# Gate projection of the second block: high and low weight halves packed into one stationary operand, with the low rows added back after evacuation

A Trainium2 kernel in raw Bass, reviewed for correctness before it was run.

## The reference

~~~python
import jax, jax.numpy as jnp
from jax import lax
import numpy as np
D_MODEL = 1024
BATCH = 1
SEQ = 1024
DEPTH = 1
D_CONV = D_MODEL
CONV_A_WIDTH = 31
D_RNN = 1536
N_RNN_HEADS = 16
RNN_HEAD_DIM = D_RNN // N_RNN_HEADS
CONV_B_WIDTH = 4
LRU_C = 8.0
D_FF = 4 * D_MODEL
EPS = 1e-6
SPLITS = (D_CONV, D_CONV, D_RNN, D_RNN, D_MODEL, D_MODEL)
D_IN = sum(SPLITS)
def rms_norm(x, g):
    xf = x.astype(jnp.float32)
    y = xf * lax.rsqrt(jnp.mean(xf * xf, axis=-1, keepdims=True) + EPS)
    return (y * g.astype(jnp.float32)).astype(x.dtype)
def layer_norm(x, g, b):
    xf = x.astype(jnp.float32)
    mu = jnp.mean(xf, axis=-1, keepdims=True)
    xc = xf - mu
    y = xc * lax.rsqrt(jnp.mean(xc * xc, axis=-1, keepdims=True) + EPS)
    return (y * g.astype(jnp.float32) + b.astype(jnp.float32)).astype(x.dtype)
def causal_depthwise_conv(u, w, b):
    k = w.shape[0]
    y = lax.conv_general_dilated(
        u, w[:, None, :].astype(u.dtype), window_strides=(1,), padding=[(k - 1, 0)],
        dimension_numbers=("NWC", "WIO", "NWC"), feature_group_count=u.shape[-1])
    return y + b
def block_diag_linear(x, w, b):
    bsz, s, c = x.shape
    xh = x.reshape(bsz, s, N_RNN_HEADS, RNN_HEAD_DIM)
    y = jnp.einsum("bshi,hij->bshj", xh, w).reshape(bsz, s, c)
    return y + b
def rg_lru(x, w_a, b_a, w_x, b_x, lam):
    s = x.shape[1]
    r = jax.nn.sigmoid(block_diag_linear(x, w_a, b_a).astype(jnp.float32))
    i = jax.nn.sigmoid(block_diag_linear(x, w_x, b_x).astype(jnp.float32))
    log_a = -LRU_C * r * jax.nn.softplus(-lam.astype(jnp.float32))
    a = jnp.exp(log_a)
    mult = jnp.sqrt(-jnp.expm1(2.0 * log_a))
    is_start = (jnp.arange(s) == 0)[None, :, None]
    mult = jnp.where(is_start, 1.0, mult)
    bterm = mult * i * x.astype(jnp.float32)
    def combine(left, right):
        a_l, b_l = left
        a_r, b_r = right
        return a_r * a_l, a_r * b_l + b_r
    _, h = lax.associative_scan(combine, (a, bterm), axis=1)
    return h.astype(x.dtype)
def first_inputs(seed: int = 0) -> dict:
    key = jax.random.key(seed)
    ks = jax.random.split(key, 32)
    f32 = jnp.float32
    L = DEPTH
    def nrm(k, shape, scale):
        return jax.random.normal(k, shape, f32) * scale
    x = jax.random.normal(ks[0], (BATCH, SEQ, D_MODEL), f32)
    g_mix = 1.0 + nrm(ks[1], (L, D_MODEL), 0.02)
    w_in = nrm(ks[2], (L, D_MODEL, D_IN), D_MODEL ** -0.5)
    b_in = nrm(ks[3], (L, D_IN), 0.02)
    conv_a_w = nrm(ks[4], (L, CONV_A_WIDTH, D_CONV), CONV_A_WIDTH ** -0.5)
    conv_a_b = nrm(ks[5], (L, D_CONV), 0.02)
    ln_g = 1.0 + nrm(ks[6], (L, D_CONV), 0.02)
    ln_b = nrm(ks[7], (L, D_CONV), 0.02)
    w_a_out = nrm(ks[8], (L, D_CONV, D_MODEL), D_CONV ** -0.5)
    conv_b_w = nrm(ks[9], (L, CONV_B_WIDTH, D_RNN), CONV_B_WIDTH ** -0.5)
    conv_b_b = nrm(ks[10], (L, D_RNN), 0.02)
    w_rg_a = nrm(ks[11], (L, N_RNN_HEADS, RNN_HEAD_DIM, RNN_HEAD_DIM), RNN_HEAD_DIM ** -0.5)
    b_rg_a = nrm(ks[12], (L, D_RNN), 0.02)
    w_rg_x = nrm(ks[13], (L, N_RNN_HEADS, RNN_HEAD_DIM, RNN_HEAD_DIM), RNN_HEAD_DIM ** -0.5)
    b_rg_x = nrm(ks[14], (L, D_RNN), 0.02)
    a0 = jax.random.uniform(ks[15], (L, D_RNN), f32, 0.9, 0.999)
    s0 = a0 ** (1.0 / LRU_C)
    lam = jnp.log(s0) - jnp.log1p(-s0)
    w_b_out = nrm(ks[16], (L, D_RNN, D_MODEL), D_RNN ** -0.5)
    w_o = nrm(ks[17], (L, D_MODEL, D_MODEL), D_MODEL ** -0.5)
    g_mlp = 1.0 + nrm(ks[18], (L, D_MODEL), 0.02)
    w_1 = nrm(ks[19], (L, D_MODEL, D_FF), D_MODEL ** -0.5)
    w_2 = nrm(ks[20], (L, D_FF, D_MODEL), D_FF ** -0.5)
    g_final = 1.0 + nrm(ks[21], (D_MODEL,), 0.02)
    return {"x": x, "g_mix": g_mix, "w_in": w_in, "b_in": b_in,
            "conv_a_w": conv_a_w, "conv_a_b": conv_a_b, "ln_g": ln_g, "ln_b": ln_b,
            "w_a_out": w_a_out, "conv_b_w": conv_b_w, "conv_b_b": conv_b_b,
            "w_rg_a": w_rg_a, "b_rg_a": b_rg_a, "w_rg_x": w_rg_x, "b_rg_x": b_rg_x,
            "lam": lam, "w_b_out": w_b_out, "w_o": w_o, "g_mlp": g_mlp,
            "w_1": w_1, "w_2": w_2, "g_final": g_final}
def first_block(x, g_mix, w_in, b_in, conv_a_w, conv_a_b, ln_g, ln_b, w_a_out,
              conv_b_w, conv_b_b, w_rg_a, b_rg_a, w_rg_x, b_rg_x, lam, w_b_out,
              w_o, g_mlp, w_1, w_2, g_final):
    cuts = np.cumsum(SPLITS)[:-1].tolist()
    for l in range(DEPTH):
        h = rms_norm(x, g_mix[l])
        z = jnp.einsum("bsd,de->bse", h, w_in[l]) + b_in[l]
        va, ga, xb, gb, sa, sb = jnp.split(z, cuts, axis=-1)
        u = va * jax.nn.sigmoid(ga)
        u = causal_depthwise_conv(u, conv_a_w[l], conv_a_b[l])
        u = jax.nn.silu(layer_norm(u, ln_g[l], ln_b[l]))
        y_a = jnp.einsum("bsc,cd->bsd", u, w_a_out[l])
        v = causal_depthwise_conv(xb, conv_b_w[l], conv_b_b[l])
        v = rg_lru(v, w_rg_a[l], b_rg_a[l], w_rg_x[l], b_rg_x[l], lam[l])
        y_b = jnp.einsum("bsc,cd->bsd", v * jax.nn.gelu(gb), w_b_out[l])
        m = jax.nn.sigmoid(sa) * y_a + jax.nn.sigmoid(sb) * y_b
        x = x + jnp.einsum("bsd,de->bse", m, w_o[l])
        h = rms_norm(x, g_mlp[l])
        f = jnp.square(jax.nn.relu(jnp.einsum("bsd,df->bsf", h, w_1[l])))
        x = x + jnp.einsum("bsf,fd->bsd", f, w_2[l])
    return rms_norm(x, g_final)
CHUNK = 64
GROUP_W = 512
N_GROUPS = 3
D_MIX = N_GROUPS * GROUP_W
H_A = 4
DH_A = GROUP_W // H_A
CONV_K = 4
POOL_WINDOWS = (2, 4, 8, 16)
N_POOL = len(POOL_WINDOWS)
DC_B = GROUP_W // N_POOL
H_C = 4
DH_C = GROUP_W // H_C
N_MEM = 256
_SIZES = (2 * GROUP_W, GROUP_W, GROUP_W, GROUP_W, 2 * H_A, GROUP_W, GROUP_W, GROUP_W, GROUP_W)
N_IN = sum(_SIZES)
_OFFS = tuple(int(v) for v in np.cumsum(_SIZES)[:-1])
def rmsnorm(x, g):
    xf = x.astype(jnp.float32)
    y = xf * lax.rsqrt(jnp.mean(xf * xf, axis=-1, keepdims=True) + EPS)
    return (y * g.astype(jnp.float32)).astype(x.dtype)
def causal_dwconv(x, w, b):
    S = x.shape[1]
    xp = jnp.pad(x, ((0, 0), (CONV_K - 1, 0), (0, 0)))
    return b + sum(xp[:, j:j + S] * w[j] for j in range(CONV_K))
def mlstm_chunkwise(q, k, v, ig, logf):
    B, S, H, D = q.shape
    NC, L = S // CHUNK, CHUNK
    to_c = lambda a: a.reshape(B, NC, L, H, D).transpose(0, 3, 1, 2, 4)
    q, k, v = to_c(q), to_c(k), to_c(v)
    ig = ig.reshape(B, NC, L, H).transpose(0, 3, 1, 2)
    logf = logf.reshape(B, NC, L, H).transpose(0, 3, 1, 2)
    b = jnp.cumsum(logf, axis=-1)
    bL = b[..., -1]
    g = bL[..., None] - b + ig
    gmax = jnp.max(g, axis=-1)
    w = jnp.exp(g - gmax[..., None])
    kv_loc = jnp.einsum('bhcld,bhcle->bhcde', k * w[..., None], v)
    n_loc = jnp.einsum('bhcld,bhcl->bhcd', k, w)
    def step(carry, inp):
        C, n, m = carry
        kv_c, n_c, bL_c, gmax_c = inp
        m_new = jnp.maximum(bL_c + m, gmax_c)
        a = jnp.exp(bL_c + m - m_new)
        bc = jnp.exp(gmax_c - m_new)
        C_new = a[..., None, None] * C + bc[..., None, None] * kv_c
        n_new = a[..., None] * n + bc[..., None] * n_c
        return (C_new, n_new, m_new), (C, n, m)
    init = (jnp.zeros((B, H, D, D), jnp.float32), jnp.zeros((B, H, D), jnp.float32),
            jnp.zeros((B, H), jnp.float32))
    mv = lambda a: jnp.moveaxis(a, 2, 0)
    _, (C_prev, n_prev, m_prev) = lax.scan(step, init, (mv(kv_loc), mv(n_loc), mv(bL), mv(gmax)))
    C_prev = jnp.moveaxis(C_prev, 0, 2)
    n_prev = jnp.moveaxis(n_prev, 0, 2)
    m_prev = jnp.moveaxis(m_prev, 0, 2)
    causal = jnp.tril(jnp.ones((L, L), dtype=bool))
    dmat = jnp.where(causal, b[..., :, None] - b[..., None, :] + ig[..., None, :], -jnp.inf)
    inter = b + m_prev[..., None]
    m_t = jnp.maximum(inter, jnp.max(dmat, axis=-1))
    s = jnp.einsum('bhcld,bhcsd->bhcls', q, k) * jnp.exp(dmat - m_t[..., None])
    a_t = jnp.exp(inter - m_t)
    num = a_t[..., None] * jnp.einsum('bhcld,bhcde->bhcle', q, C_prev) + jnp.einsum('bhcls,bhcse->bhcle', s, v)
    den = a_t * jnp.einsum('bhcld,bhcd->bhcl', q, n_prev) + jnp.sum(s, axis=-1)
    h = num / jnp.maximum(jnp.abs(den), jnp.exp(-m_t))[..., None]
    return h.transpose(0, 2, 3, 1, 4).reshape(B, S, H, D)
def mlstm_branch(qk_raw, v, o, ig, fg, conv_w, conv_b, norm_g):
    B, S, _ = v.shape
    f32 = jnp.float32
    qk = jax.nn.silu(causal_dwconv(qk_raw, conv_w, conv_b))
    q, k = jnp.split(qk, 2, axis=-1)
    q = q.astype(f32).reshape(B, S, H_A, DH_A)
    k = k.astype(f32).reshape(B, S, H_A, DH_A) * (DH_A ** -0.5)
    vh = v.astype(f32).reshape(B, S, H_A, DH_A)
    h = mlstm_chunkwise(q, k, vh, ig.astype(f32), jax.nn.log_sigmoid(fg.astype(f32)))
    h = jax.nn.sigmoid(o.astype(f32)).reshape(B, S, H_A, DH_A) * h
    h = h * lax.rsqrt(jnp.mean(h * h, axis=-1, keepdims=True) + EPS)
    h = h * norm_g.astype(f32).reshape(H_A, DH_A)
    return h.reshape(B, S, GROUP_W).astype(v.dtype)
def pool_branch(u, w, scale):
    B, S, _ = u.shape
    uf = u.astype(jnp.float32).reshape(B, S, N_POOL, DC_B)
    cs = jnp.cumsum(uf, axis=1)
    t1 = jnp.arange(1, S + 1, dtype=jnp.float32)
    pooled = []
    for gi, win in enumerate(POOL_WINDOWS):
        c = cs[:, :, gi]
        lo = jnp.pad(c, ((0, 0), (win, 0), (0, 0)))[:, :S]
        cnt = jnp.minimum(t1, float(win))[None, :, None]
        pooled.append((c - lo) / cnt)
    p = (jnp.stack(pooled, axis=2) - uf).astype(u.dtype)
    y = jnp.einsum('bsgc,gcd->bsgd', p, w).reshape(B, S, GROUP_W)
    return y * scale
def mem_attn_branch(qc, mem, mem_norm_g, w_kv):
    B, S, _ = qc.shape
    mn = rmsnorm(mem, mem_norm_g)
    kv = mn @ w_kv
    km, vm = jnp.split(kv, 2, axis=-1)
    km = km.reshape(B, N_MEM, H_C, DH_C)
    vm = vm.reshape(B, N_MEM, H_C, DH_C)
    q = qc.reshape(B, S, H_C, DH_C)
    s = jnp.einsum('bshd,bmhd->bhsm', q, km).astype(jnp.float32) * (DH_C ** -0.5)
    p = jax.nn.softmax(s, axis=-1).astype(vm.dtype)
    return jnp.einsum('bhsm,bmhd->bshd', p, vm).reshape(B, S, GROUP_W)
def second_inputs(seed: int = 0) -> dict:
    key = jax.random.key(seed)
    ks = jax.random.split(key, 16)
    nrm = jax.random.normal
    f32 = jnp.float32
    x = nrm(ks[0], (BATCH, SEQ, D_MODEL), f32)
    mem = nrm(ks[1], (BATCH, N_MEM, D_MODEL), f32)
    norm_g = 1.0 + 0.1 * nrm(ks[2], (DEPTH, D_MODEL), f32)
    w_in = nrm(ks[3], (DEPTH, D_MODEL, N_IN), f32) * D_MODEL ** -0.5
    b_i = 0.1 * nrm(ks[4], (DEPTH, H_A), f32)
    b_f = jnp.linspace(3.0, 6.0, H_A, dtype=f32)[None, :] + 0.1 * nrm(ks[5], (DEPTH, H_A), f32)
    b_gates = jnp.concatenate([b_i, b_f], axis=-1)
    conv_w = nrm(ks[6], (DEPTH, CONV_K, 2 * GROUP_W), f32) * CONV_K ** -0.5
    conv_b = 0.02 * nrm(ks[7], (DEPTH, 2 * GROUP_W), f32)
    mlstm_norm_g = 1.0 + 0.1 * nrm(ks[8], (DEPTH, GROUP_W), f32)
    pool_w = nrm(ks[9], (DEPTH, N_POOL, DC_B, DC_B), f32) * DC_B ** -0.5
    pool_scale = 1.0 + 0.1 * nrm(ks[10], (DEPTH, GROUP_W), f32)
    mem_norm_g = 1.0 + 0.1 * nrm(ks[11], (DEPTH, D_MODEL), f32)
    w_mem_kv = nrm(ks[12], (DEPTH, D_MODEL, 2 * GROUP_W), f32) * D_MODEL ** -0.5
    w_out = nrm(ks[13], (DEPTH, D_MIX, D_MODEL), f32) * D_MIX ** -0.5
    final_norm_g = 1.0 + 0.1 * nrm(ks[14], (D_MODEL,), f32)
    return {"x": x, "mem": mem, "norm_g": norm_g, "w_in": w_in, "b_gates": b_gates,
            "conv_w": conv_w, "conv_b": conv_b, "mlstm_norm_g": mlstm_norm_g,
            "pool_w": pool_w, "pool_scale": pool_scale, "mem_norm_g": mem_norm_g,
            "w_mem_kv": w_mem_kv, "w_out": w_out, "final_norm_g": final_norm_g}
def second_block(x, mem, norm_g, w_in, b_gates, conv_w, conv_b, mlstm_norm_g, pool_w, pool_scale,
              mem_norm_g, w_mem_kv, w_out, final_norm_g):
    for l in range(DEPTH):
        h = rmsnorm(x, norm_g[l])
        proj = h @ w_in[l]
        qk_raw, v, o, z_a, gates, u, z_b, qc, z_c = jnp.split(proj, _OFFS, axis=-1)
        gates = gates + b_gates[l]
        ig, fg = gates[..., :H_A], gates[..., H_A:]
        y_a = mlstm_branch(qk_raw, v, o, ig, fg, conv_w[l], conv_b[l], mlstm_norm_g[l]) * jax.nn.silu(z_a)
        y_b = pool_branch(u, pool_w[l], pool_scale[l]) * jax.nn.silu(z_b)
        y_c = mem_attn_branch(qc, mem, mem_norm_g[l], w_mem_kv[l]) * jax.nn.silu(z_c)
        x = x + jnp.concatenate([y_a, y_b, y_c], axis=-1) @ w_out[l]
    return rmsnorm(x, final_norm_g)
def setup_inputs(seed=0):
    out = dict(first_inputs(seed))
    for name, value in second_inputs(seed + 1).items():
        if name != "x":
            out[name + "_2"] = value
    return out
def reference(
    x, g_mix, w_in, b_in, conv_a_w, conv_a_b, ln_g, ln_b, w_a_out, conv_b_w, conv_b_b, w_rg_a,
    b_rg_a, w_rg_x, b_rg_x, lam, w_b_out, w_o, g_mlp, w_1, w_2, g_final, mem_2, norm_g_2,
    w_in_2, b_gates_2, conv_w_2, conv_b_2, mlstm_norm_g_2, pool_w_2, pool_scale_2, mem_norm_g_2,
    w_mem_kv_2, w_out_2, final_norm_g_2,
):
    x = first_block(
        x, g_mix, w_in, b_in, conv_a_w, conv_a_b, ln_g, ln_b, w_a_out, conv_b_w, conv_b_b,
        w_rg_a, b_rg_a, w_rg_x, b_rg_x, lam, w_b_out, w_o, g_mlp, w_1, w_2, g_final,
    )
    return second_block(
        x, mem_2, norm_g_2, w_in_2, b_gates_2, conv_w_2, conv_b_2, mlstm_norm_g_2, pool_w_2,
        pool_scale_2, mem_norm_g_2, w_mem_kv_2, w_out_2, final_norm_g_2,
    )
_drawn_inputs = setup_inputs
def setup_inputs(seed=0):
    import zlib
    import numpy as np
    out = dict(_drawn_inputs(seed))
    spreads = {}
    factors = {'g_mix': 4.681,
     'conv_a_b': 3.622,
     'ln_g': 16.255,
     'ln_b': 26.858,
     'b_rg_a': 8.0,
     'b_rg_x': 8.0,
     'g_mlp': 3.041,
     'conv_b_2': 40.015,
     'mem_norm_g_2': 8.0,
     'mlstm_norm_g_2': 4.378,
     'pool_scale_2': 4.824}
    for name, (base, spread) in spreads.items():
        noise = np.random.default_rng([zlib.crc32(name.encode()), seed]).standard_normal(out[name].shape)
        drawn = base * np.exp(spread * noise) if base else spread * noise
        out[name] = __import__('jax').numpy.asarray(drawn.astype(out[name].dtype))
    for name, factor in factors.items():
        out[name] = (out[name] * factor).astype(out[name].dtype)
    return out
~~~

## The kernel before

This version passed the check below.

Parts that the change does not touch are left out, as marked.

~~~python
import concourse.bass as bass
from concourse import mybir
from contextlib import ExitStack
F32 = mybir.dt.float32
F32R = mybir.dt.float32r
ALU = mybir.AluOpType
ACT = mybir.ActivationFunctionType
P = 128
HALF = 512
KB = 1024
SEQ = 1024
D = 1024
D_RNN = 1536
HEADS, HEAD = 16, 96
TAPS_A, TAPS_B = 31, 4
D_FF = 4096
EPS = 1e-6
LRU_C = 8.0
GROUP = 512
HD = 128
NH = GROUP // HD
TAPS_C = 4
N_MEM = 256
WINDOWS = (2, 4, 8, 16)
NT = SEQ // P
DT = D // P
BIG = 3.0e38
Z_VA, Z_GA, Z_XB, Z_GB, Z_SA, Z_SB = 0, D, 2 * D, 2 * D + D_RNN, 2 * D + 2 * D_RNN, 3 * D + 2 * D_RNN
Y_QK, Y_V, Y_O, Y_ZA = 0, 2 * GROUP, 3 * GROUP, 4 * GROUP
Y_G = 5 * GROUP
Y_U = Y_G + 2 * NH
Y_ZB, Y_QC, Y_ZC = Y_U + GROUP, Y_U + 2 * GROUP, Y_U + 3 * GROUP
PARAMS = [("g_mix", 8), ("b_in", 56), ("conv_a_b", 8), ("ln_g", 8), ("ln_b", 8), ("conv_b_b", 12),
# ... lines 34 to 36 left out
ROWS = sum(n for _, n in PARAMS)
assert ROWS == 4 * P
NG, GT = D_RNN // (3 * P), 3
NR = D_RNN // P
PAIRS = [(0, 0), (1, 0), (0, 1), (1, 1), (2, 1), (1, 2), (2, 2)]
FC = D_FF // D
NM = N_MEM // P
NP, PAIR = NT // 2, 2 * P
PAD_A, PAD_B, PAD_C, PAD_U = TAPS_A - 1, TAPS_B - 1, TAPS_C - 1, 16
SCALE = float(HD) ** -0.5
# ... lines 47 to 85 left out
def build_program(nc, A, out):
    ctx = ExitStack()
    with ctx:
# ... lines 89 to 126 left out
        C = lambda name, j: par[:, offsets[name] + j:offsets[name] + j + 1]
        CH = lambda name, j: parh[:, offsets[name] + j:offsets[name] + j + 1]
        banks = [ctx.enter_context(nc.psum_tensor(f"bank{i}", [P, HALF], F32)) for i in range(8)]
# ... lines 130 to 146 left out
        EARLY, STAGED = 2, 5
        MIX = [("ya", 0), ("ya", 1), ("ya", 2), ("sa", 5), ("ya", 3), ("sa", 6), ("ya", 4), ("sa", 7), ("ya", 5), ("ya", 6), ("ya", 7)]
        FIRST = [("xb", 0, 0), ("gb", 0, 0), ("gb", 0, 1)]
# ... lines 150 to 177 left out
        KV_AT = {5: (0, 1), 6: tuple(range(2, NH))}
# ... lines 179 to 221 left out
        def weight_tiles(k):
            _, kt, cols = blocks[k]
            n = kt * cols
            return (raw[k % 2][:, 0:n], whi[k % 3][:, 0:n], wlo[k % 3][:, 0:n])
        def weight_views(k):
            _, kt, cols = blocks[k]
            n = kt * cols
# ... lines 229 to 242 left out
        G = [sb(f"gelu{t}", "g", o + 4096 * t, [P, SEQ]) for t in range(GT)]; o += 4096 * GT
# ... lines 244 to 254 left out
        KEPT = DT - 2
        NE, NO = (TAPS_A + 1) // 2, TAPS_A // 2
# ... lines 257 to 263 left out
        uc_dram = nc.dram_tensor("uc_dram", (KEPT, P, SEQ), F32).ap()
# ... lines 265 to 273 left out
        xcols = [sb(f"xcols{n}", "g", 64 * KB + 2048 * n, [P, HALF]) for n in range(2)]
        squares = [sb(f"squares{n}", "g", 68 * KB + 2048 * n, [P, HALF]) for n in range(2)]
        h2 = pair("h2", "g", 0, DT)
        factor = sb("factor", "g", 64 * KB, [P, SEQ])
        tmp = [sb(f"tmp{n}", "g", 68 * KB + 2048 * n, [P, HALF]) for n in range(2)]
        ff = pair("ff", "h", 0, DT)
        GG, GF2 = small[:, 64:72], gcol[:, :].rearrange("p (j n) -> p j n", n=2)
        g_final, norm_g = (par[:, offsets[n]:offsets[n] + DT] for n in ("g_final", "norm_g_2"))
        mem_in = sb("mem_in", "g", 24 * KB, [P, NM, D])
        mem_sq = sb("mem_sq", "g", 32 * KB, [P, D])
        mn = pair("mn", "g", 8 * KB, DT, N_MEM)
        km = sb("km", "g", 0, [P, NH, N_MEM])
        vm = sb("vm", "g", 4 * KB, [P, NM, GROUP])
        sqm = [sb(f"sqm{n}", "g", 36 * KB + 2048 * n, [P, HALF]) for n in range(4)]
        square_sum = [sb(f"square_sum{n}", "g", 44 * KB + 4096 * n, [P, SEQ]) for n in range(2)]
        GW = 32 + NH
        gates_raw = sb("gates_raw", "g", 52 * KB, [P, DT, GW])
        gates_hi, gates_lo = (sb(f"gates_{n}", "g", 52 * KB + 4 * DT * GW * m, [P, DT, GW], F32R) for m, n in ((1, "hi"), (2, "lo")))
        tmp2 = [sb(f"tmp_2_{n}", "g", 73 * KB + 2048 * n, [P, HALF]) for n in range(4)]
        h3 = pair("h3", "h", 0, DT)
        y1 = x1
        row = [sb(f"row{n}", "g", (57 + 4 * n if n < 4 else 81) * KB, [P, SEQ]) for n in range(5)]
        R = lambda n: row[n][0:NH, :]
        chunks = lambda n: row[n][0:NH, :].rearrange("p (c t) -> p c t", t=P)
        bias = small[:, 80:82]
        mm4, mp4 = small[0:NH, 84:92], small[0:NH, 92:100]
        rows_dram = nc.dram_tensor("rows_dram", (2, NH, SEQ), F32).ap()
        mp_dram = nc.dram_tensor("mp_dram", (NH, NT), F32).ap()
        sz_dram = nc.dram_tensor("sz_dram", (NH, P, SEQ), F32).ap()
        uw = [sb(f"uw{n}", "g", 8 * KB + 4224 * n, [P, PAD_U + SEQ]) for n in range(3)]
        zb = sb("zb", "g", 8 * KB + 4224 * 3, [P, SEQ])
        yp = pair("yp", "g", 25 * KB, NH)
        qc = sb("qc", "g", 8 * KB, [P, SEQ])
# ... lines 307 to 317 left out
        D_, K_, M_ = ([sb(f"{name}{n}", "g", o + 4096 * m + 2048 * n, [P, NH, P]) for n in range(2)]
                      for m, name in enumerate(("dec", "kts", "mb")))
        o += 3 * 4096
        N_ = [sb("dens0", "g", o, [P, NH, P]), sb("dens1", "g", 64 * KB + 4224, [P, NH, P])]; o += 2048
# ... lines 322 to 337 left out
        SA_AT_SILU = [(0, 2), (0, 6), (1, 1)]
# ... lines 339 to 346 left out
        points = Points({n: ctx.enter_context(nc.semaphore(n)) for n in signals}
                        | {f"{n}_landed": ctx.enter_context(nc.semaphore(f"{n}_landed")) for n in landings})
        up, at, now = points.up, points.at, points.now
        place = {}
        def sync(sp):
            w = Once(sp)
            loaded = [0]
            def landed(name, *point):
                return up(f"{name}_landed", *point, by=16)
            def ahead(k):
                while loaded[0] <= min(k + 1, last_block):
# ... lines 358 to 363 left out
                    for n, ((c0, c1), src) in enumerate(pieces):
                        point = [("raw", i)] if n == len(pieces) - 1 else []
                        sp.dma_start(view[:, :, c0:c1], src).then_inc(*landed(f"raw{i % 2}", *point))
            def load_x(half, j):
                sp.dma_start(x_in[:, j:j + 2, cut(half)], x_t[:, j:j + 2, cut(half)]).then_inc(*landed(f"x{half}_{j}", ("x_in", j, half)))
            def load_gates(g):
                for n in range(2):
# ... lines 371 to 374 left out
                    for m, (dst, src) in enumerate(pieces):
                        point = [("gate_w", g, n)] if m == len(pieces) - 1 else []
                        sp.dma_start(dst, src).then_inc(*landed(f"gate{n}", *point))
            sp.dma_start(par[:, 0:DT], A["par"][:, 0:DT]).then_inc(*landed("gain_in", ("g_mix",)))
            for j in range(0, DT, 2):
                load_x(0, j)
                ahead(0)
            sp.dma_start(ident[:], A["ident"]).then_inc(*landed("ident", ("ident",)))
            sp.dma_start(par[:, DT:], A["par"][:, DT:]).then_inc(*landed("par", ("par_in",)))
            load_x(1, 0)
            ahead(1)
            for j in range(2, DT, 2):
                load_x(1, j)
            sp.dma_start(mask[:], A["mask"]).then_inc(*landed("mask", ("mask",)))
            ahead(number["xb", 0, 2] + 3)
            def spill(j):
                ahead(number["va", j + 2] + 1)
                w.wait_ge(*at("uc", j))
                sp.dma_start(uc_dram[j], u_in[j % 2][:, 0:SEQ]).then_inc(*landed(f"spill{j % 2}", ("spilled", j)))
            for g in range(NG):
                load_gates(g)
# ... lines 396 to 401 left out
            for j in range(KEPT):
                w.wait_ge(*at("spilled", j))
                sp.dma_start(uc[j][:], uc_dram[j]).then_inc(*landed(f"uc{j}", ("reloaded", j)))
            ahead(number["ya", DT - 1] + 3)
            for j in range(DT):
                ahead(number["wo", j] + 2)
                for half in range(2):
                    if j:
                        w.wait_ge(*at("x1", j - 1, half))
                    else:
                        w.wait_ge(*at("un_lo", DT - 1, 1))
                        w.wait_ge(*at("mixed", DT - 1, 1))
                    sp.dma_start(xcols[half][:], x_t[:, j, cut(half)]).then_inc(
                        *landed(f"xc{half}", ("xcols", j, half)))
            ahead(number["w1", FC - 1, DT - 1] + 2)
            w.wait_ge(*at("w1", FC - 1, DT - 1, 1))
            sp.dma_start(mem_in[:], A["mem_2"][0].rearrange("(t p) d -> p t d", p=P)).then_inc(*landed("mem", ("mem_in",)))
            w.wait_ge(*at("cleared"))
            sp.dma_start(gates_raw[:, :, 0:NH], gate_cols(Y_G)).then_inc(*landed("gates"))
            sp.dma_start(gates_raw[:, :, 32:GW], gate_cols(Y_G + NH)).then_inc(*landed("gates", ("gates_in",)))
            sp.dma_start(rcnt[:], A["rcnt"]).then_inc(*landed("rcnt", ("rcnt",)))
            ahead(number["w2", FC - 1, DT - 1] + 2)
            sp.dma_start(bias[0:NH, 0:1], A["b_gates_2"][:, 0:NH].rearrange("l n -> n l")).then_inc(*landed("bias"))
            sp.dma_start(bias[32:32 + NH, 0:1], A["b_gates_2"][:, NH:2 * NH].rearrange("l n -> n l")).then_inc(
                *landed("bias", ("bias",)))
            ahead(number["zc", 0])
            w.wait_ge(*at("m_row"))
            sp.dma_start(rows_dram[0], R(1)).then_inc(*landed("row_out"))
            w.wait_ge(*at("nb_row"))
            sp.dma_start(rows_dram[1], R(4)).then_inc(*landed("row_out"))
            sp.dma_start(mp_dram, mp4).then_inc(*landed("row_out", ("rows_out",)))
            w.wait_ge(*at("rows_out"))
            sp.dma_start(mprev[:].rearrange("p (h c) -> p h c", h=NH), mp_dram.partition_broadcast(P)).then_inc(
                *landed("mp", ("mprev",)))
            def load_maxima(c):
                tok = slice(c * P, (c + 1) * P)
                if c >= 2:
                    w.wait_ge(*at("den", c - 2))
                sp.dma_start(M_[c % 2][:], rows_dram[0, :, tok].partition_broadcast(P)).then_inc(*landed(f"mb{c % 2}", ("mb", c)))
            def load_floors(c):
                tok = slice(c * P, (c + 1) * P)
                if c >= 2:
                    w.wait_ge(*at("v2", c - 2))
                sp.dma_start(N_[c % 2][:], rows_dram[1, :, tok].partition_broadcast(P)).then_inc(*landed(f"nb{c % 2}", ("nb", c)))
            def store_gate(g):
                for half in range(2):
                    w.wait_ge(*at("za_gate", g, half))
                    sp.dma_start(sz_dram[g, :, cut(half)], work[0][:, cut(half)]).then_inc(*landed(f"sz_out{half}", ("sz_out", g, half)))
            def load_gate(p):
                for half in range(2):
                    w.wait_ge(*at("sz_out", NH - 2, half))
                w.wait_ge(*at("qk_scores", 2 * p + 1))
                w.wait_ge(*at("k_turned", min(2 * p + 1, NT - 2)))
                sp.dma_start(sz[:, 0:NH - 1, both(p)], sz_dram[0:NH - 1, :, both(p)].rearrange("h p t -> p h t")).then_inc(
                    *landed(f"sz_in{p}", ("sz", p)))
            def store(t):
                w.wait_ge(*at("x3", t))
                sp.dma_start(out_rows[:, t, :], x3[t % 4][:]).then_inc(*landed(f"out{t % 4}", ("stored", t)))
            ahead(number["qk", 2])
            w.wait_ge(*at("oc", 3, 1, 1))
# ... lines 462 to 467 left out
            for c in range(NT):
# ... lines 469 to 473 left out
                if c == NH - 1:
                    w.wait_ge(*at("za", NH - 1, 1))
                    sp.dma_start(last_raw[:], w_out2[0:GROUP, 3 * PAIR:4 * PAIR].rearrange("(k p) c -> p k c", p=P)).then_inc(
                        *landed("last", ("last_raw",)))
                    sp.dma_start(grow[:], A["final_norm_g_2"].partition_broadcast(P)).then_inc(*landed("gain", ("gain",)))
                if c + 2 < NT:
                    load_floors(c + 2)
# ... lines 481 to 489 left out
        def tensor(pe):
            w = Once(pe)
            ring = Rota(8)
            def bank(*name):
# ... lines 494 to 497 left out
                return banks[i]
            def three_products(target, left, right, start, point=None, stop=True):
                (lh, ll), (rh, rl) = left, right
                pe.matmul(target, lh, rh, start=start, stop=False, skip_group_check=True)
                pe.matmul(target, lh, rl, start=False, stop=False, skip_group_check=True)
                last = pe.matmul(target, ll, rh, start=False, stop=stop and point is not None, skip_group_check=True)
                if point:
                    last.then_inc(*up("pe_done", *point))
            def block_product(k, name, right, right_name, half, c=0, kt=DT, k0=0, stop=True, used=True):
                hi, lo = weight_views(k)
                b = bank(*name)
# ... lines 509 to 605 left out
            def var_sum(half):
                w.wait_ge(*at("sq_total", DT - 1, half))
                w.wait_ge(*at("free", *sum_users[2 + half]))
                pe.matmul(sum_banks[half][:], ones_sq[:], sq_total[:, cut(half)], start=True, stop=True).then_inc(
                    *up("pe_done", ("var_sum", half)))
            for j in range(EARLY, DT - 1):
# ... lines 612 to 629 left out
            def x1_sum(half):
                w.wait_ge(*at("square_total", DT - 1, half))
                pe.matmul(sum_banks[half][:], ones_sq[:], squares[half][:], start=True, stop=True, skip_group_check=True).then_inc(
                    *up("pe_done", ("square_sum", half)))
            for j in range(DT):
                for half in range(2):
                    block_product(number["wo", j], ("wo", j, half), mx, "mx", half, used=half == 1)
            def stat_sums(half):
                w.wait_ge(*at("square_sums", DT - 1, half))
                for n in range(2):
                    for t in range(half * 4, half * 4 + 4):
                        last = pe.matmul(stat_bank[:, n * NT + t:n * NT + t + 1], square_sum[n][:, t * P:(t + 1) * P], ones[:, 0:1],
                                         start=True, stop=True, skip_group_check=True)
                last.then_inc(*up("pe_done", ("stat", half)))
            def turn_memory(j):
                b = bank("mem", j)
                w.wait_ge(*at("mem_normed", 0))
                w.wait_ge(*at("mem_normed", 1))
                for q in range(4):
                    turned = pe.transpose(b[:, q * P:(q + 1) * P], mem_in[:, q % 2, (j + q // 2) * P:(j + q // 2 + 1) * P], ident[:])
                turned.then_inc(*up("pe_done", ("mem_turned", j)))
            def key_block(c):
                k, b = number["kv", c], bank("kv", c)
# ... lines 653 to 682 left out
                        turn_memory(4 * j - 6)
            for c in range(2, NH):
                key_block(c)
            for j in (DT - 2, DT - 1):
                block_product(number["w2", FC - 1, j], ("w2", FC - 1, j, 0), ff, f"ff{FC - 1}", 0, used=False)
            block_product(number["w2", FC - 1, DT - 2], ("w2", FC - 1, DT - 2, 1), ff, f"ff{FC - 1}", 1)
            stat_sums(0)
            def tiles_together(keys, half, right, right_name, middle=None):
                together = [bank(*key, half) for key in keys]
                for n in range(DT):
                    if middle and n == 4:
                        middle()
                    w.wait_ge(*at(f"{right_name}_lo", n, half))
                    for key, b in zip(keys, together):
                        if key == ("gates",):
                            hi, lo, target, used = gates_hi, gates_lo, b[0:GW, :], []
                            w.wait_ge(*at("gates_lo"))
                        else:
                            (hi, lo), target, used = weight_views(number[key]), b[:], [("used", number[key])] if half else []
                            w.wait_ge(*at("w", number[key]))
                        point = [(*key, half)] + used if n == DT - 1 else None
                        three_products(target, (hi[:, n, :], lo[:, n, :]), (right[0][n][:, cut(half)], right[1][n][:, cut(half)]), n == 0,
                                       point)
            def factors(column, half, name, b=None):
                w.wait_ge(*at("r12", half))
                spread(column, half, name, b)
            tiles_together([("w2", FC - 1, DT - 1)], 1, ff, f"ff{FC - 1}", lambda: factors(8, 0, "h3_scale"))
            second_scale = bank("h3_scale", 1)
            value_banks = [bank("values", q) for q in range(NM)]
            for c in range(NH, 2 * NH):
                value_block(c, value_banks)
            stat_sums(1)
            ring.names, ring.turn = ring.names + [("x1_var", 0), ("stat", 1)], 6
            tiles_together([("gates",), ("u", 0)], 0, h3, "h3", lambda: factors(8, 1, "h3_scale", second_scale))
            block_product(number["u", 1], ("u", 1, 0), h3, "h3", 0, used=False)
            tiles_together([("gates",), ("u", 0)], 1, h3, "h3")
            block_product(number["u", 1], ("u", 1, 1), h3, "h3", 1)
# ... lines 720 to 735 left out
            for c in range(NT):
                last = pe.transpose(b[:, c * NH:(c + 1) * NH], row[0][0:NH, c * P:(c + 1) * P], ident[0:NH, 0:NH])
            last.then_inc(*up("pe_done", ("x_turned",)))
            for half in range(2):
                spread(0, half, "y1_scale")
# ... lines 741 to 744 left out
            for g in range(NH):
                for tp in range(NT // 2):
# ... lines 747 to 749 left out
                    for q in range(2):
                        last = pe.matmul(b[:, q * N_MEM:(q + 1) * N_MEM], qc[:, (2 * tp + q) * P:(2 * tp + q + 1) * P], km[:, g, :],
                                         start=True, stop=True)
                    last.then_inc(*up("pe_done", ("scores", g, tp)))
                block(("zc", g), h3, "h3")
                for tp in range(NT // 2):
                    b = bank("pt", g, tp)
                    w.wait_ge(*at("pr", g, tp))
                    for mt in range(NM):
                        for q in range(2):
                            last = pe.transpose(b[:, (mt * 2 + q) * P:(mt * 2 + q + 1) * P], pr[tp][:, q, mt * P:(mt + 1) * P], ident[:])
                    last.then_inc(*up("pe_done", ("pt_turned", g, tp)))
                if g + 1 < NH:
                    block(("qc", g + 1), h3, "h3")
                for half in range(2):
# ... lines 765 to 767 left out
                    for mt in range(NM):
                        last = pe.matmul(b[:], vm[:, mt, g * P:(g + 1) * P], pt[:, mt, cut(half)], start=mt == 0, stop=mt == NM - 1)
                    last.then_inc(*up("pe_done", ("read_out", g, half)))
            for c4 in range(4):
                add_block(("oc", c4), yc, "yc", NH)
            for j in range(2 * NH):
                block(("qk", j), h3, "h3")
            def turn_values(g):
                w.wait_ge(*at("v_copy", g, 1))
                for half in range(2):
                    b = bank("v_turn", g, half)
                    for q in range(4):
                        last = pe.transpose(b[:, q * P:(q + 1) * P], work[g % 2][:, (half * 4 + q) * P:(half * 4 + q + 1) * P], ident[:])
                    last.then_inc(*up("pe_done", ("v_turned", g, half)))
            for g in range(NH):
                for half in range(2):
# ... lines 784 to 878 left out
        def scalar(act):
# ... lines 880 to 1139 left out
            def km_tile(c):
                w.wait_ge(*at("kv", c))
                act.activation(km[:, c, :], bank("kv", c)[:, 0:N_MEM], ACT.Copy).then_inc(*did(("km", c), ("free", "kv", c)))
            for f in range(FC):
                for j in range(DT):
# ... lines 1145 to 1159 left out
            for j in range(DT - 2):
                ahead(number["w2", FC - 1, j] + 2)
                if j in (3, 4):
                    for m in range(4 * j - 12, 4 * j - 8):
                        memory_tile(m)
                if j:
                    for half in range(2):
                        stat_square(j - 1, half)
                if j == 1:
                    for t in range(NM):
                        w.wait_ge(*at("mem_in"))
                        w.wait_ge(*now("act_done"))
                        act.activation(mem_sq[:], mem_in[:, t, :], ACT.Square, accum_out=stat[:, 16 + t:17 + t]).then_inc(
                            *did(("mem_square", t)))
                    for t in range(NM):
                        root(slice(16 + t, 17 + t), f"mem{t}")
                if j == 4:
                    w.wait_ge(*at("gates_in"))
                    split_hi(("gates_hi",), gates_hi[:], gates_raw[:])
            km_tile(0)
            km_tile(1)
            for c in range(2, NH):
                ahead(number["kv", c] + 2)
                km_tile(c)
            for half in range(2):
                stat_square(DT - 3, half)
            def h3_part(half, *tiles):
                for j in tiles:
                    n = (half * DT + j) % 4
                    w.wait_ge(*at("h3_z", j, half))
                    w.wait_ge(*at("w2", FC - 1, DT - 1, half))
                    split_hi(("h3_hi", j, half), h3[0][j][:, cut(half)], tmp2[n][:])
            columns = lambda n, half: slice(8 * n + 4 * half, 8 * n + 4 * half + 4)
            for j in (DT - 2, DT - 1):
# ... lines 1194 to 1205 left out
            ahead(number["u", 0])
            root(columns(0, 1), "r1_1")
            h3_part(0, 4)
            root(columns(1, 1), "r2_1")
            h3_part(0, 5, 6, 7)
            for q in range(NM):
                w.wait_ge(*at("values", q))
                act.activation(vm[:, q, :], bank("values", q)[:], ACT.Copy).then_inc(*did(("vm", q), ("free", "values", q)))
            ahead(number["u", 1])
            def gate_rows(half):
                b = bank("gates", half)
                w.wait_ge(*at("bias"))
                w.wait_ge(*at("gates", half))
                act.activation(row[0][0:NH, cut(half)], b[0:NH, :], ACT.Identity, bias=bias[0:NH, 0:1]).then_inc(*did(("i_gate", half)))
                act.activation(row[1][32:32 + NH, cut(half)], b[32:32 + NH, :], ACT.Identity, bias=bias[32:32 + NH, 0:1]).then_inc(
                    *did(("f_gate", half), ("free", "gates", half)))
            def u_tile(g, half):
                w.wait_ge(*at("u", g, half))
                w.wait_ge(*(at("pooled_lo", g - 1) if g else at("u_clear")))
                act.activation(uw[0][:, PAD_U + half * HALF:PAD_U + (half + 1) * HALF], bank("u", g, half)[:], ACT.Copy).then_inc(
                    *did(("u_copy", g, half), ("free", "u", g, half)))
            def split_pooled(g):
                w.wait_ge(*at("pooled", g))
                split_hi(("pooled_hi", g), yp[0][g][:], uw[1 if g in (0, 2) else 2][:, PAD_U:])
            def zb_tile(g):
                for half in range(2):
                    w.wait_ge(*at("zb", g, half))
                    if g:
                        w.wait_ge(*at("zb_gate", g - 1, half))
                    else:
                        w.wait_ge(*at("h3_lo", 4 + half, 1))
# ... lines 1237 to 1249 left out
            split_pooled(0)
            u_tile(1, 0)
            u_tile(1, 1)
            ahead(number["u", 2])
            for g in range(NH):
                zb_tile(g)
                if g + 1 < NH:
                    ahead(number["zb", g + 1])
                split_yp(g)
                if g < 2:
                    split_pooled(g + 1)
                    u_tile(g + 2, 0)
                    u_tile(g + 2, 1)
                ahead(number["u", g + 3] if g + 3 < NH else number["zb", NH - 1] if g == 1 else number["ob", min(g - 2, 1)])
                if g == 0:
                    act.activation(R(2), row[1][32:32 + NH, :], ACT.Copy).then_inc(*did(("f_row",)))
                    w.wait_ge(*at("f_min"))
                    act.activation(R(3), R(3), ACT.Exp).then_inc(*did(("f_exp",)))
                    w.wait_ge(*now("act_done"))
                    act.activation(R(3), R(3), ACT.Ln, bias=1.0).then_inc(*did(("f_ln",)))
                if g == 1:
                    split_pooled(3)
            for c4 in range(4):
                ahead(number["ob", c4] + 2)
            def qc_tile(g):
                ahead(number["qc", g] + 2)
                for half in range(2):
                    w.wait_ge(*at("qc", g, half))
                    w.wait_ge(*(at("scores", g - 1, NT // 2 - 1) if g else at("yp_product", NH - 1, 1)))
                    act.activation(qc[:, cut(half)], bank("qc", g, half)[:], ACT.Copy).then_inc(
                        *did(("qc_copy", g, half), ("free", "qc", g, half)))
            qc_tile(0)
            for g in range(NH):
# ... lines 1283 to 1297 left out
                for tp in range(NT // 2):
# ... lines 1299 to 1301 left out
                    act.activation(pt[:, :, tp * 2 * P:(tp + 1) * 2 * P], bank("pt", g, tp)[:].rearrange("p (m t) -> p m t", m=NM),
                                   ACT.Copy).then_inc(*did(("pt", g, tp), ("free", "pt", g, tp)))
                if g + 1 < NH:
                    qc_tile(g + 1)
# ... lines 1306 to 1314 left out
            for j in range(2 * NH):
                to = (q_all if j < NH else k_all)[:, j % NH, :]
                ahead(number["qk", j] + 2)
                for half in range(2):
                    w.wait_ge(*at("qk", j, half))
                    w.wait_ge(*(at("qk_conv", j - 1) if j else at("qk_pad")))
                    act.activation(work[0][:, PAD_C + half * HALF:PAD_C + (half + 1) * HALF], bank("qk", j, half)[:], ACT.Copy).then_inc(
                        *did(("qk_copy", j, half), ("free", "qk", j, half)))
                w.wait_ge(*at("qk_conv", j))
                w.wait_ge(*(at("qk_silu", j - 1) if j else at("qk_pad")))
                act.activation(work[1][:, PAD_C:PAD_C + SEQ], to, ACT.Tanh).then_inc(*did(("qk_tanh", j)))
            for g in range(NH):
                ahead(number["v", g] + 2)
                for half in range(2):
# ... lines 1329 to 1331 left out
                    else:
                        w.wait_ge(*at("v_turned", g - 2, 1))
                    act.activation(work[g % 2][:, cut(half)], bank("v", g, half)[:], ACT.Copy).then_inc(
                        *did(("v_copy", g, half), ("free", "v", g, half)))
            def front(c):
# ... lines 1337 to 1450 left out
        def vector(dve):
# ... lines 1452 to 1598 left out
            LAST = 3 * NE
# ... lines 1600 to 1855 left out
            def square_sums(j, half):
# ... lines 1857 to 1863 left out
                else:
                    dve.tensor_copy(total, sq_[:]).then_inc(*did())
                    dve.tensor_scalar(weighted, sq_[:], GF2[:, j, 1:2], None, ALU.mult).then_inc(*did(("square_sums", j, half)))
            def x2_tile(f, j, half):
                b = bank("w2", f, j, half)
# ... lines 1869 to 1902 left out
            for j in range(DT - 2):
# ... lines 1904 to 1908 left out
                    x2_tile(FC - 1, j, half)
                if j:
                    for half in range(2):
                        square_sums(j - 1, half)
                if j == 1:
                    for t in range(NM):
                        w.wait_ge(*at("mem_square", t))
                        mean(slice(16 + t, 17 + t), f"mem{t}")
                    for t in range(NM):
                        inverse(slice(16 + t, 17 + t), f"mem{t}")
                        own()
                        dve.tensor_scalar(mem_in[:, t, :], mem_in[:, t, :], stat[:, 16 + t:17 + t], None, ALU.mult).then_inc(
                            *did(("mem_normed", t)))
                if j == 4:
                    w.wait_ge(*at("gates_hi"))
                    split_lo(("gates_lo",), gates_lo[:], gates_raw[:], gates_hi[:])
            for c in range(2, NH):
                ahead(number["kv", c] + 2)
            for half in range(2):
                square_sums(DT - 3, half)
            columns = lambda n, half: slice(8 * n + 4 * half, 8 * n + 4 * half + 4)
            def means(half):
                w.wait_ge(*at("stat", half))
                both_ = stat[:, 0:2 * NT].rearrange("p (n t) -> p n t", n=2)[:, :, 4 * half:4 * half + 4]
                dve.tensor_copy(both_, stat_bank[:, 0:2 * NT].rearrange("p (n t) -> p n t", n=2)[:, :, 4 * half:4 * half + 4]).then_inc(
                    *did(("free", "stat", half)))
                own()
                mean(columns(0, half), f"r1_{half}")
            def second_means(half):
                r1, r2, square = stat[:, columns(0, half)], stat[:, columns(1, half)], small[:, 72 + 4 * half:76 + 4 * half]
                inverse(columns(0, half), f"r1_{half}")
# ... lines 1940 to 2008 left out
            def gate_maxima():
# ... lines 2010 to 2022 left out
                dve.scalar_tensor_tensor(R(4), R(3), -1.0, R(1), ALU.mult, ALU.subtract).then_inc(*did(("nb_row",)))
            def silu2(to, scratch, b, points_):
                dve.scalar_tensor_tensor(to, scratch, 1.0, b, ALU.add, ALU.mult).then_inc(*did(*points_))
            def add_blocks(key, before):
                for c4 in range(4):
                    ahead(number[key, c4] + 2)
                    for c in range(2):
                        for half in range(2):
                            j, b = c4 * 2 + c, bank(key, c4, c, half)
                            w.wait_ge(*at(key, c4, c, half))
                            w.wait_ge(*at(before, j, half))
                            dve.tensor_tensor(y1[j][:, cut(half)], y1[j][:, cut(half)], b[:], ALU.add).then_inc(
# ... lines 2035 to 2057 left out
                    w.wait_ge(*at("zb_tanh", g, half))
                    if g:
                        w.wait_ge(*at("yp_product", g - 1, 1))
                    silu2(zb[:, cut(half)], tmp2[half][:], bank("zb", g, half)[:], [("zb_gate", g, half), ("free", "zb", g, half)])
            def yp_tile(g):
                for half in range(2):
                    t, b = tmp2[2 + half], bank("pw", g, half)
                    w.wait_ge(*at("pw", g, half))
                    w.wait_ge(*at("zb_gate", g, half))
                    if g:
                        w.wait_ge(*at("yp_lo", g - 1, half))
                    dve.scalar_tensor_tensor(t[:], b[:], CH("pool_scale_2", g), zb[:, cut(half)], ALU.mult, ALU.mult).then_inc(
                        *did(("yp_product", g, half), ("free", "pw", g, half)))
                    w.wait_ge(*at("yp_hi", g, half))
                    split_lo(("yp_lo", g, half), yp[1][g][:, cut(half)], t[:], yp[0][g][:, cut(half)])
            ahead(number["zb", 0])
            ahead(number["pw", 0])
            pooled(0)
            ahead(number["u", 2])
            for g in range(NH):
                zb_tile(g)
                if g + 1 < NH:
                    ahead(number["zb", g + 1])
                yp_tile(g)
                if g < 2:
                    pooled(g + 1)
                ahead(number["u", g + 3] if g + 3 < NH else number["zb", NH - 1] if g == 1 else number["ob", min(g - 2, 1)])
                if g == 0:
                    gate_sums()
                if g == 1:
                    pooled(3)
# ... lines 2089 to 2098 left out
            for g in range(NH):
                ahead(number["qc", g] + 2)
                for tp in range(NT // 2):
# ... lines 2102 to 2107 left out
                    own()
                    dve.tensor_scalar(top, top, -SCALE, None, ALU.mult).then_inc(*did(("top", g, tp)))
                    w.wait_ge(*at("exp", g, tp, 1))
                    dve.reciprocal(total, total).then_inc(*did())
                    own()
                    for q in range(2):
                        dve.tensor_scalar(pr[tp][:, q, :], pr[tp][:, q, :], total[:, q:q + 1], None, ALU.mult).then_inc(
                            *did(*([("pr", g, tp)] if q else [])))
                ahead(number["zc", g] + 2)
# ... lines 2117 to 2134 left out
            for j in range(2 * NH):
# ... lines 2136 to 2138 left out
                for m in range(TAPS_C):
                    weight, source = CH("conv_w_2", m * 2 * NH + j), work[0][:, m:m + SEQ]
                    if m == 0:
                        dve.tensor_scalar(to, source, weight, CH("conv_b_2", j), ALU.mult, ALU.add).then_inc(*did())
                    else:
                        own()
                        dve.scalar_tensor_tensor(to, source, weight, to, ALU.mult, ALU.add).then_inc(
                            *did(*([("qk_conv", j)] if m == TAPS_C - 1 else [])))
                w.wait_ge(*at("qk_tanh", j))
                dve.scalar_tensor_tensor(to, work[1][:, PAD_C:PAD_C + SEQ], 1.0, to, ALU.add, ALU.mult).then_inc(*did(("qk_silu", j)))
                if j >= NH:
                    own()
                    dve.tensor_scalar(to, to, SCALE, None, ALU.mult).then_inc(*did(("k_scaled", j)))
            for g in range(NH):
                ahead(number["v", g] + 2)
# ... lines 2154 to 2326 left out
def kernel(**inputs):
# ... lines 2328 to 2343 left out
    for name, a in [*inputs.items(), *constants.items()]:
        a = np.ascontiguousarray(a)
        arrays[f"in_{name}"] = a
        A[name] = nc.dram_tensor(f"in_{name}", a.shape, mybir.dt.from_np(a.dtype), kind="ExternalInput").ap()
    out = nc.dram_tensor("out_0", (1, SEQ, D), F32, kind="ExternalOutput").ap()
# ... lines 2349 to 2352 left out
~~~

## The change

The eight mLSTM gate columns are projected with weights split into a rounded part and a residual. The change puts both parts side by side in one 100-column stationary tile, `gates_w`, so each contraction tile needs two matmuls instead of three. Output rows 0–3 and 32–35 hold the high-weight products, and rows 64–67 and 96–99 hold the residual products. ScalarE copies the residual rows to a scratch row, and VectorE adds them to the gate rows before the gate mathematics starts.

~~~diff
--- before.py
+++ after.py
@@ -285,11 +285,11 @@
         km = sb("km", "g", 0, [P, NH, N_MEM])
         vm = sb("vm", "g", 4 * KB, [P, NM, GROUP])
         sqm = [sb(f"sqm{n}", "g", 36 * KB + 2048 * n, [P, HALF]) for n in range(4)]
         square_sum = [sb(f"square_sum{n}", "g", 44 * KB + 4096 * n, [P, SEQ]) for n in range(2)]
-        GW = 32 + NH
+        GW = 64 + 32 + NH
         gates_raw = sb("gates_raw", "g", 52 * KB, [P, DT, GW])
-        gates_hi, gates_lo = (sb(f"gates_{n}", "g", 52 * KB + 4 * DT * GW * m, [P, DT, GW], F32R) for m, n in ((1, "hi"), (2, "lo")))
+        gates_w = sb("gates_w", "g", 77 * KB + 2048 * 2, [P, DT, GW], F32R)
         tmp2 = [sb(f"tmp_2_{n}", "g", 73 * KB + 2048 * n, [P, HALF]) for n in range(4)]
         h3 = pair("h3", "h", 0, DT)
         y1 = x1
         row = [sb(f"row{n}", "g", (57 + 4 * n if n < 4 else 81) * KB, [P, SEQ]) for n in range(5)]
@@ -416,10 +416,11 @@
             ahead(number["w1", FC - 1, DT - 1] + 2)
             w.wait_ge(*at("w1", FC - 1, DT - 1, 1))
             sp.dma_start(mem_in[:], A["mem_2"][0].rearrange("(t p) d -> p t d", p=P)).then_inc(*landed("mem", ("mem_in",)))
             w.wait_ge(*at("cleared"))
-            sp.dma_start(gates_raw[:, :, 0:NH], gate_cols(Y_G)).then_inc(*landed("gates"))
-            sp.dma_start(gates_raw[:, :, 32:GW], gate_cols(Y_G + NH)).then_inc(*landed("gates", ("gates_in",)))
+            for c0, col in ((0, Y_G), (32, Y_G + NH), (64, Y_G), (96, Y_G + NH)):
+                sp.dma_start(gates_raw[:, :, c0:c0 + NH], gate_cols(col)).then_inc(
+                    *landed("gates", *([("gates_in",)] if c0 == 96 else [])))
             sp.dma_start(rcnt[:], A["rcnt"]).then_inc(*landed("rcnt", ("rcnt",)))
             ahead(number["w2", FC - 1, DT - 1] + 2)
             sp.dma_start(bias[0:NH, 0:1], A["b_gates_2"][:, 0:NH].rearrange("l n -> n l")).then_inc(*landed("bias"))
             sp.dma_start(bias[32:32 + NH, 0:1], A["b_gates_2"][:, NH:2 * NH].rearrange("l n -> n l")).then_inc(
@@ -694,15 +695,19 @@
                         middle()
                     w.wait_ge(*at(f"{right_name}_lo", n, half))
                     for key, b in zip(keys, together):
                         if key == ("gates",):
-                            hi, lo, target, used = gates_hi, gates_lo, b[0:GW, :], []
                             w.wait_ge(*at("gates_lo"))
-                        else:
-                            (hi, lo), target, used = weight_views(number[key]), b[:], [("used", number[key])] if half else []
-                            w.wait_ge(*at("w", number[key]))
-                        point = [(*key, half)] + used if n == DT - 1 else None
-                        three_products(target, (hi[:, n, :], lo[:, n, :]), (right[0][n][:, cut(half)], right[1][n][:, cut(half)]), n == 0,
+                            for m in range(2):
+                                last = pe.matmul(b[0:GW, :], gates_w[:, n, :], right[m][n][:, cut(half)], start=n + m == 0,
+                                                 stop=n + m == DT, skip_group_check=True)
+                            if n == DT - 1:
+                                last.then_inc(*up("pe_done", (*key, half)))
+                            continue
+                        hi, lo = weight_views(number[key])
+                        w.wait_ge(*at("w", number[key]))
+                        point = [(*key, half)] + ([("used", number[key])] if half else []) if n == DT - 1 else None
+                        three_products(b[:], (hi[:, n, :], lo[:, n, :]), (right[0][n][:, cut(half)], right[1][n][:, cut(half)]), n == 0,
                                        point)
             def factors(column, half, name, b=None):
                 w.wait_ge(*at("r12", half))
                 spread(column, half, name, b)
@@ -1174,9 +1179,9 @@
                     for t in range(NM):
                         root(slice(16 + t, 17 + t), f"mem{t}")
                 if j == 4:
                     w.wait_ge(*at("gates_in"))
-                    split_hi(("gates_hi",), gates_hi[:], gates_raw[:])
+                    split_hi(("gates_hi",), gates_w[:], gates_raw[:])
             km_tile(0)
             km_tile(1)
             for c in range(2, NH):
                 ahead(number["kv", c] + 2)
@@ -1217,9 +1222,12 @@
                 w.wait_ge(*at("bias"))
                 w.wait_ge(*at("gates", half))
                 act.activation(row[0][0:NH, cut(half)], b[0:NH, :], ACT.Identity, bias=bias[0:NH, 0:1]).then_inc(*did(("i_gate", half)))
                 act.activation(row[1][32:32 + NH, cut(half)], b[32:32 + NH, :], ACT.Identity, bias=bias[32:32 + NH, 0:1]).then_inc(
-                    *did(("f_gate", half), ("free", "gates", half)))
+                    *did(("f_gate", half)))
+                for r0 in (0, 32):
+                    act.activation(row[4][r0:r0 + NH, cut(half)], b[64 + r0:64 + r0 + NH, :], ACT.Copy).then_inc(
+                        *did(*([("low_gates", half), ("free", "gates", half)] if r0 else [])))
             def u_tile(g, half):
                 w.wait_ge(*at("u", g, half))
                 w.wait_ge(*(at("pooled_lo", g - 1) if g else at("u_clear")))
                 act.activation(uw[0][:, PAD_U + half * HALF:PAD_U + (half + 1) * HALF], bank("u", g, half)[:], ACT.Copy).then_inc(
@@ -1261,8 +1269,9 @@
                     u_tile(g + 2, 0)
                     u_tile(g + 2, 1)
                 ahead(number["u", g + 3] if g + 3 < NH else number["zb", NH - 1] if g == 1 else number["ob", min(g - 2, 1)])
                 if g == 0:
+                    w.wait_ge(*at("gates_sum", 1))
                     act.activation(R(2), row[1][32:32 + NH, :], ACT.Copy).then_inc(*did(("f_row",)))
                     w.wait_ge(*at("f_min"))
                     act.activation(R(3), R(3), ACT.Exp).then_inc(*did(("f_exp",)))
                     w.wait_ge(*now("act_done"))
@@ -1920,9 +1929,10 @@
                         dve.tensor_scalar(mem_in[:, t, :], mem_in[:, t, :], stat[:, 16 + t:17 + t], None, ALU.mult).then_inc(
                             *did(("mem_normed", t)))
                 if j == 4:
                     w.wait_ge(*at("gates_hi"))
-                    split_lo(("gates_lo",), gates_lo[:], gates_raw[:], gates_hi[:])
+                    low = gates_w[:, :, 64:GW]
+                    split_lo(("gates_lo",), low, gates_raw[:, :, 64:GW], low)
             for c in range(2, NH):
                 ahead(number["kv", c] + 2)
             for half in range(2):
                 square_sums(DT - 3, half)
@@ -2069,8 +2079,14 @@
                     dve.scalar_tensor_tensor(t[:], b[:], CH("pool_scale_2", g), zb[:, cut(half)], ALU.mult, ALU.mult).then_inc(
                         *did(("yp_product", g, half), ("free", "pw", g, half)))
                     w.wait_ge(*at("yp_hi", g, half))
                     split_lo(("yp_lo", g, half), yp[1][g][:, cut(half)], t[:], yp[0][g][:, cut(half)])
+            for half in range(2):
+                w.wait_ge(*at("low_gates", half))
+                for r0, n in ((0, 0), (32, 1)):
+                    to = row[n][r0:r0 + NH, cut(half)]
+                    dve.tensor_tensor(to, to, row[4][r0:r0 + NH, cut(half)], ALU.add).then_inc(
+                        *did(*([("gates_sum", half)] if r0 else [])))
             ahead(number["zb", 0])
             ahead(number["pw", 0])
             pooled(0)
             ahead(number["u", 2])
~~~

## The check

The check is the build for the chip, then a run in the instruction-level simulator with its race detector on. The run must end, and the outputs must be finite and agree with the reference within bounds. The ways it can end:

A. it passes
B. a data race: two accesses to the same memory (SBUF, PSUM or DRAM) that nothing orders, a PSUM bank conflict among them
C. a semaphore race: a wait that different increments can meet, or an increment or clear that is not ordered with a wait and can change what the wait sees
D. deadlock or hang: instructions wait on each other for ever, whether the build finds the cycle, the simulator stops, or the run times out
E. NaN or inf turns up in an output or on the way
F. wrong values: finite, but they differ from the reference by more than the check allows
G. a read of memory that was never written or still holds another tile's data, or an access out of bounds
H. the build refuses the kernel: no space, an operand or instruction that the hardware rules do not allow, or a check of the builder such as low-precision accumulation
I. the chip stops the program with an error

## The review, before the run

**Addresses, the riskiest point.** `GW` is now 100, so an `[P, DT, GW]` fp32 tile takes 8·100·4 = 3200 bytes per partition.
- `gates_raw` runs from 52 KB to 55.125 KB. The three old gate tiles ended at 55.375 KB, so it stays inside their area.
- `gates_w` starts at `77 * KB + 2048 * 2`, which is 81 KB, and ends at 84.125 KB. `tmp2` ends exactly at 81 KB, so those two are disjoint.
- `row[4]` also starts at 81 KB (`57 + 4 * n if n < 4 else 81`) and ends at 85 KB. `gates_w` lies wholly inside it.

Before the change this address held no gate weights, and the visible write of `row[4]` is the much later `nb_row`. Now `gate_rows(half)` writes `row[4][r0:r0 + NH, cut(half)]` as soon as the gate bank of that half is ready.

For half 0 that covers partitions 0–3 and 32–35, bytes 81 KB to 83 KB. `gates_w[:, n, :]` sits at 81 KB + 400·n, so the write hits n = 0 to 5.

TensorE still needs those bytes. `tiles_together([("gates",), ("u", 0)], 1, h3, "h3")` reads all of `gates_w` again for half 1. The only PE wait in `gate_rows(0)` is `at("gates", 0)`, which says nothing about half 1.

**Can the order of calls rescue it?** The calls of `gate_rows` are in a part left out. `u_tile` and `gate_rows` take `half` as an argument, while `zb_tile` loops over halves inside. That suggests the calls are interleaved by half, with `gate_rows(0)` ahead of `u_tile(0, 1)`.
- If some `h3_part(1, …)` calls come first, TensorE can be reading `gates_w` for half 1 while ScalarE overwrites it. Nothing orders the two.
- If every `h3_part(1, …)` comes after `gate_rows(0)`, the overwrite is ordered before the half-1 reads through `h3_hi` and `h3_lo`. The result is then wrong gates with no race.
- Only a `gate_rows(0)` placed after a wait that covers the half-1 gate matmuls, such as one on `("gates", 1)` or `("u", 0, 1)`, is safe. The change adds no such wait.

The half-1 parts are on TensorE's critical path and become available from the mid-point of half 0, so they probably come first. That makes a race the likelier outcome.

**Matmul arithmetic and flags.** `start=n + m == 0` holds only at n=0, m=0, and `stop=n + m == DT` only at n=7, m=1. High rows give Whi·(hhi+hlo) and low rows give Wlo·(hhi+hlo), so their sum is the full product. Eight contraction tiles × two matmuls accumulate into one bank, 100 partitions × 512 columns. This is safe.

**Weight split.** `split_hi` fills all 100 columns. `split_lo` rewrites columns 64–99 in place, elementwise, after `at("gates_hi")`. TensorE waits on `gates_lo`, which implies both. This is safe.

**DMA counts.** Four loads add 64 to the `gates` semaphore, and `gates_in` is attached to the last, so a wait for it needs the full total. The clear of `gates_raw` is not shown. It should cover the wider tile if it uses `[:]`; the padding columns feed only unread output rows.

**Bank release.** `("free", "gates", half)` moved to the last of the four ScalarE reads, at partition 96. The bank cannot be reused early.

**Sums.** VectorE waits for `low_gates`, which follows `i_gate` and `f_gate` in ScalarE order. All start partitions match (0 with 0, 32 with 32). The `f_row` copy waits on `("gates_sum", 1)`, which covers half 0 as well. Later VectorE readers of `row[0]` should be covered by `own()` inside `pooled(0)`.

**Deadlock.** VectorE stops for `low_gates` before `ahead(number["zb", 0])`. The gate matmuls need only earlier blocks and h3. A cycle would require `u_clear` to come after the sums, which is unlikely.

**Least trust:** the shared address of `gates_w` and `row[4]` between the two gate halves.

Chances: A 0.13, B 0.62, C 0.01, D 0.03, E 0.01, F 0.16, G 0.02, H 0.02, I 0.00.

Forecast: B

## The result

The version read memory that it had not written, or went out of bounds.

~~~text
RuntimeError: Attempt to read data for sbuf tensor gates_w_259 (id: 216) accessed memory that's potentially conflicting with
  - row4_284 (line 102, 
~~~

## The repair

A later version passed the same check. Against the failing version:

~~~diff
--- before.py
+++ after.py
@@ -282,19 +282,19 @@
         mem_in = sb("mem_in", "g", 24 * KB, [P, NM, D])
         mem_sq = sb("mem_sq", "g", 32 * KB, [P, D])
         mn = pair("mn", "g", 8 * KB, DT, N_MEM)
         km = sb("km", "g", 0, [P, NH, N_MEM])
         vm = sb("vm", "g", 4 * KB, [P, NM, GROUP])
         sqm = [sb(f"sqm{n}", "g", 36 * KB + 2048 * n, [P, HALF]) for n in range(4)]
         square_sum = [sb(f"square_sum{n}", "g", 44 * KB + 4096 * n, [P, SEQ]) for n in range(2)]
         GW = 64 + 32 + NH
         gates_raw = sb("gates_raw", "g", 52 * KB, [P, DT, GW])
-        gates_w = sb("gates_w", "g", 77 * KB + 2048 * 2, [P, DT, GW], F32R)
+        gates_w = sb("gates_w", "g", 26 * KB, [P, DT, GW], F32R)
         tmp2 = [sb(f"tmp_2_{n}", "g", 73 * KB + 2048 * n, [P, HALF]) for n in range(4)]
         h3 = pair("h3", "h", 0, DT)
         y1 = x1
         row = [sb(f"row{n}", "g", (57 + 4 * n if n < 4 else 81) * KB, [P, SEQ]) for n in range(5)]
         R = lambda n: row[n][0:NH, :]
         chunks = lambda n: row[n][0:NH, :].rearrange("p (c t) -> p c t", t=P)
         bias = small[:, 80:82]
         mm4, mp4 = small[0:NH, 84:92], small[0:NH, 92:100]
         rows_dram = nc.dram_tensor("rows_dram", (2, NH, SEQ), F32).ap()
~~~

## Why

**The fault.** Two tiles share bytes, and the change makes their lifetimes overlap.

`gates_w = sb("gates_w", "g", 77 * KB + 2048 * 2, [P, DT, GW], F32R)` starts at 81 KB. With `GW` = 100 it takes 8·100·4 = 3200 bytes per partition, so it ends at 84.125 KB. `row[4]` comes from `(57 + 4 * n if n < 4 else 81) * KB` and covers 81 to 85 KB. `gates_w` lies wholly inside it.

The same change gives `row[4]` an early writer. `gate_rows(half)` now copies the residual rows into `row[4][r0:r0 + NH, cut(half)]`. For half 0 that is partitions 0–3 and 32–35, bytes 81 to 83 KB. Each `gates_w[:, n, :]` takes 400 bytes, so the copy lands on n = 0 to 5.

**Order of events.**
- TensorE finishes the gate products of half 0 and signals `("gates", 0)`.
- It then runs the last three products of `("u", 0)` and `block_product(number["u", 1], ("u", 1, 0), h3, "h3", 0, used=False)`; its body is partly left out, but with `kt=DT` and three products a contraction tile it is 8·3 = 24 matmuls.
- Only after that does it start `tiles_together([("gates",), ("u", 0)], 1, h3, "h3")`, which reads all of `gates_w` again.
- ScalarE's `gate_rows(0)` waits for `at("bias")` and `at("gates", 0)`. Neither says that the half-1 reads are over.

So the copy into `row[4]` can come before the half-1 reads. The message reports a read for `gates_w_259` that met memory conflicting with `row4_284`. That fits this order: the bytes had passed to `row[4]` when the read came. Writes of half 1 do no harm, because `gate_rows(1)` waits for `("gates", 1)`.

**The repair.** One line changes: `gates_w` moves to `26 * KB` and covers 26 to 29.125 KB. It no longer shares a byte with any `row` tile. This cures the overlap rather than hiding it, and the version passed the same check.

The new place has tenants too.
- `mem_in` covers 24 to 32 KB. In ScalarE order, `memory_tile(m)` for m = 4 to 7 precedes `split_hi(("gates_hi",), …)` in trip j = 4. The body of `memory_tile` is left out, but it presumably waits for the transposes that read `mem_in`.
- `yp` starts at 25 KB. `split_pooled` waits for `at("pooled", g)`, and VectorE reaches `pooled(0)` only after waiting for `low_gates` of both halves. By then both sets of gate matmuls are complete.

The packing, the two-matmul loop, the four DMAs and the added sums stay as they were, so by themselves they are not at fault.

**Not settled.** The message is cut off and names no reading instruction. The calls of `gate_rows` and `h3_part(1, …)` are left out, so it is open whether the copy was unordered against the half-1 reads or ordered ahead of them.

## On a chip

Yes, harm is likely: where ScalarE's copy lands first, the half-1 gate matmuls take residual gate values as weights on partitions 0–3 and 32–35, so gates of tokens 512–1023 come out wrong with no error from the overlap itself. This rests on the code's addresses and waits and on the Trainium skill, page "Trainium Architecture — The Big Picture", which says engines run in parallel and synchronise only through semaphores; no chip run is shown.

## The review in hindsight

The review named the cause: `gates_w` inside `row[4]`, `gate_rows(0)` writing n = 0 to 5, and TensorE reading them again for half 1. It chose another letter, B, and gave G only 0.02.

The step that went wrong is the choice of outcome. It treated the ordered case as "The result is then wrong gates with no race" and otherwise concluded "That makes a race the likelier outcome." The first assumes that the read would be carried out. `gates_w` and `row4` are separate named tensors over the same bytes, so a read through `gates_w` after a write through `row[4]` is a read of another tile's data. That holds whether or not a semaphore orders the two, and it can stop the run before any value is compared.

The review did not count them. The placement of the `gate_rows` calls is left out, so the uncertainty about a race was fair.

## What to carry to other kernels

When a tile is placed by hand at an address, list every other tile over those bytes and compare the last read of one with the first write of the other. Do it again for any tile that gains an earlier writer in the same change. If an operand is read once per half, a wait for the first half's result does not free it. Two names over one address can fail as a read of another tile's data, even if the accesses are ordered.
